# A change to a kernel

A Trainium2 kernel in raw Bass. Each change is traced through the code before it is run; then its result is given, and at the end why.

## The inputs

From the reference program:

~~~python
D_MODEL = 1024
BATCH = 1
SEQ = 512
DEPTH = 1
EPS = 1e-6
CHUNK = 128
SSD_INNER = D_MODEL
SSD_HEADDIM = 64
SSD_HEADS = SSD_INNER // SSD_HEADDIM
SSD_GROUPS = 2
SSD_STATE = 128
SSD_CONV = 4
SSD_CONV_DIM = SSD_INNER + 2 * SSD_GROUPS * SSD_STATE
LRU_WIDTH = D_MODEL
LRU_BLOCKS = 4
LRU_BLOCK = LRU_WIDTH // LRU_BLOCKS
LRU_CONV = 4
LRU_C = 8.0
RET_HEADS = 4
RET_QK_DIM = D_MODEL // (2 * RET_HEADS)
RET_V_DIM = D_MODEL // RET_HEADS
RET_WIDTH = RET_HEADS * RET_V_DIM
ROPE_BASE = 10000.0
FFN_DIM = 3 * D_MODEL
FFN_CONV = 3
N_BRANCHES = 3
IN_SPLITS = (SSD_INNER, SSD_CONV_DIM, SSD_HEADS, LRU_WIDTH, LRU_WIDTH,
             RET_HEADS * RET_QK_DIM, RET_HEADS * RET_QK_DIM, RET_WIDTH, RET_WIDTH,
             N_BRANCHES * D_MODEL)
IN_PROJ_DIM = sum(IN_SPLITS)
DEPTH_2 = 2
N_A_LAYERS = DEPTH_2 // 2
N_B_LAYERS = DEPTH_2 - N_A_LAYERS
D_FF = 2816
FFN_HALF = 0.5
MEM_TOKENS = 256
MEM_HEADS = 4
MEM_HEAD_DIM = 64
MEM_WIDTH = MEM_HEADS * MEM_HEAD_DIM
def setup_inputs(seed=0):
    out = dict(first_inputs(seed))
    for name, value in second_inputs(seed + 1).items():
        if name != "x":
            out[name + "_2"] = value
    return out
def setup_inputs(seed=0):
    import zlib
    import numpy as np
    out = dict(_drawn_inputs(seed))
    spreads = {}
    factors = {'ssd_conv_b': 2.708,
     'ssd_norm': 3.94,
     'lru_b_a': 8.0,
     'lru_b_i': 8.0,
     'norm_ffn': 2.726,
     'ffn_conv_b': 3.8,
     'mem_norm_g_2': 8.0,
     'g_mem_q_2': 8.0,
     'g_mem_k_2': 8.0,
     'g_q_lora_2': 8.0,
     'g_q_nope_2': 8.0,
     'g_q_rope_2': 8.0,
     'kv_norm_g_2': 8.0,
     'g_ckv_2': 8.0,
     'g_k_nope_2': 8.0,
     'g_k_rope_2': 8.0}
    for name, (base, spread) in spreads.items():
        noise = np.random.default_rng([zlib.crc32(name.encode()), seed]).standard_normal(out[name].shape)
        drawn = base * np.exp(spread * noise) if base else spread * noise
        out[name] = __import__('jax').numpy.asarray(drawn.astype(out[name].dtype))
    for name, factor in factors.items():
        out[name] = (out[name] * factor).astype(out[name].dtype)
    return out
~~~

## The kernel

This version passes the check below. Parts that the changes do not touch are left out, as marked.

~~~python
from contextlib import ExitStack
import numpy as np
import concourse.bass as bass
from concourse import mybir
F32 = mybir.dt.float32
F32R = mybir.dt.float32r
I32 = mybir.dt.int32
ALU = mybir.AluOpType
ACT = mybir.ActivationFunctionType
AX = mybir.AxisListType
P = 128
S = 512
D = 1024
DT = D // P
CH = S // P
EPS = 1e-6
KB = 8
# ... lines 18 to 21 left out
H = S // 2
KH = KB // 2
# ... lines 24 to 57 left out
ST, PANELS = schedule()
# ... lines 59 to 63 left out
PAIRED = [q // 2 + KH * (q % 2) for q in range(DT)]
# ... lines 65 to 103 left out
class PairedHeads:
    def __init__(self, sems, pairs, chunks, u0, t0, keys, scale, probs, p_tok, stat, cat):
        (self.scored, self.max_ready, self.exp_done, self.prob_ready, self.pt_done, self.pt_copied, self.pv_done,
         self.pv_taken) = sems
        self.pairs, self.chunks, self.u0, self.t0, self.keys, self.scale = pairs, chunks, u0, t0, keys, scale
# ... lines 109 to 122 left out
    def columns(self, k, side, which, e=None):
# ... lines 124 to 145 left out
def build(nc, A, out):
    with ExitStack() as ctx:
        def sb(stack, name, shape, dt=F32):
            return stack.enter_context(nc.sbuf_tensor(name, shape, dt))
        def sem(name):
            return ctx.enter_context(nc.semaphore(name))
# ... lines 152 to 155 left out
        h_hi = sb(ctx, "h_hi", [P, DT, S], F32R)
        h_lo = sb(ctx, "h_lo", [P, DT, S], F32R)
        x = sb(ctx, "x", [P, DT, S])
        stage = sb(ctx, "stage", [P, 2, S])
        tmp = sb(ctx, "tmp", [P, 4, S])
        cpad = sb(ctx, "cpad", [P, 2, S + 4])
        acc = sb(ctx, "acc", [P, S])
        rstd = sb(ctx, "rstd", [P, S])
# ... lines 164 to 168 left out
        with ExitStack() as one:
# ... lines 170 to 173 left out
            with ExitStack() as r1:
# ... lines 175 to 178 left out
                grown2 = sb(r1, "grown", [P, 2, S])
                b_tok = sb(r1, "b_tok", [P, SSD_GROUPS, CH - 1, P])
                tok = sb(r1, "tok", [P, 4, CH * SSD_HEADS])
            with ExitStack() as r1:
                qk = sb(r1, "qk", [P, DT, S])
                v_tok = sb(r1, "v_tok", [P, CH, D])
                sgl = sb(r1, "sgl", [P, DT, S])
            with ExitStack() as r1:
                x_in = sb(r1, "x_in", [P, DT, S])
                mg_hi = sb(r1, "mg_hi", [P, DT, S], F32R)
                mg_lo = sb(r1, "mg_lo", [P, DT, S], F32R)
            r1 = one.enter_context(ExitStack())
            sb(r1, "region1", [P, 3 * DT, S])
# ... lines 192 to 212 left out
        with ExitStack() as two:
# ... lines 214 to 222 left out
            with ExitStack() as m:
                rsv_hi = sb(m, "rsv_hi", [P, KH, 3 * H], F32R)
                rsv_lo = sb(m, "rsv_lo", [P, KH, 3 * H], F32R)
# ... lines 226 to 229 left out
            with ExitStack() as m:
                sb(m, "rsv_pad", [P, 2 * KH, 3 * H])
# ... lines 232 to 264 left out
        square_slot = [tmp[:, j] for j in range(4)] + [stage[:, j] for j in range(2)] + [acc[:]]
# ... lines 266 to 273 left out
        rope_in = [cpad[:, 0, 4:], cpad[:, 1, 4:], stage[:, 0], stage[:, 1]]
        rope2, angle, turns = cpad[:, :, 4:], ckv[:, 0], ckv[:, 1]
        ret_out = [[stage[:, 0], stage[:, 1]], [cpad[:, 0, 4:], cpad[:, 1, 4:]]]
        x_squares = [tmp[:, k] for k in range(4)] + [stage[:, k] for k in range(2)] + [acc[:], spare[:, 0]]
        by_token = lambda ap: ap.rearrange("p a (b n) -> p (a b) n", n=MEM)
        mem1_hi, mem1_lo = by_token(h_hi[:, 4:8]), by_token(h_lo[:, 4:8])
# ... lines 280 to 282 left out
        mem_vt1 = rstd[:].rearrange("p (a n) -> p a n", n=MEM)
        cq_hi, cq_lo = h_hi[:, 0:3], h_lo[:, 0:3]
        left, right = slice(0, H), slice(H, S)
        RAW_OF = {"b11": 0, "b21": 1, "t1": 2, "t3": 3, "c": 4, "t2": 5, "t4": 6}
        HIGH_OF = {"b11": 0, "b21": 1, "t1": 2, "t2": 3, "c": 4, "t3": 5, "t4": 6}
# ... lines 288 to 294 left out
        def unit_high(kind):
            at = 2 * (ST["wo0"].n + 4) + HIGH_OF[kind]
            return w_hi[:, at // 2 % HL, S * (at % 2):S * (at % 2) + S]
        def unit_bank(p, which):
            t = ST["wo0"].t + KH
            return ps[:, ((t % BANKS, (t + 1) % BANKS, (t + 2) % BANKS), ((t + 3) % BANKS, AUX + 2, AUX + 3))[p][which], 0:H]
        gated_tile = [gated_a[:, k] if k < 18 else gated_b[:, k - 18] for k in range(UNITS)]
        rsv_rooms = [r[:].rearrange("p k n -> p (k n)")[:, S * j:S * j + S] for r in (rsv_hi, rsv_lo) for j in range(3 * KH // 2)]
        gated_hi = Parts([pairs_a_low[:, j] for j in range(7)] + [pairs_b_low[:, j] for j in range(2)]
                         + rsv_rooms + [pairs_b_low[:, 2]])
# ... lines 305 to 310 stand in the diff
            def __init__(self, first, last):
                self.first, self.last = first, last
            def __getitem__(self, at):
                return self.first[:, at[1]] if at[1] < H2 else self.last[:, at[1] - H2]
        warm_set = sem("warm_set")
        gain_loaded = sem("gain_loaded")
        ones_loaded = sem("ones_loaded")
        const_loaded = sem("const_loaded")
        head_hi = sem("head_hi")
# ... lines 320 to 336 left out
        posted = sem("posted")
# ... lines 338 to 419 left out
        p1_done = sem("p1_done")
# ... lines 421 to 425 left out
        z_made = sem("z_made")
        z_squared = sem("z_squared")
        sums_made = sem("sums_made")
        x_high = sem("x_high")
        x_low = sem("x_low")
# ... lines 431 to 474 left out
        def vcol(name, c, i=None, step=0):
            return col(vec, VCOL[name] + c, i, step)
# ... lines 477 to 508 left out
        def _(sp):
# ... lines 510 to 533 left out
            def unit_load(u, i=None):
# ... lines 535 to 542 left out
                sp.dma_start(unit_raw("t1", p), src[:, 0:S]).then_inc(t1_loaded[p], 16)
# ... lines 544 to 559 left out
            for t in range(DT):
                sp.wait_ge(posted, last.s + t + 1)
# ... lines 562 to 564 left out
        def _(pool):
            def split_run(run):
# ... lines 567 to 571 left out
                def beside(n):
# ... lines 573 to 576 left out
                    nc.gpsimd.tensor_tensor(by_tile(w_hi[:, n % HL]), by_tile(raw[:, n % RAW]),
                                            by_tile(w_hi[:, n % HL]).bitcast(F32), ALU.subtract).then_inc(lo_by_pool, 1)
# ... lines 579 to 594 left out
            pool.wait_ge(posted, ST["br0"].s + 8)
# ... lines 596 to 599 left out
            for c in range(DT):
                pool.wait_ge(posted, ST["br2"].s + c + 1)
                k = c // 2 + RET_HEADS * (c % 2)
                pool.dma_start(x_in[:, k], A["x"][:, k]).then_inc(x_again[k], 16)
            pool.wait_ge(posted, ST["s0a_out"].s + 8)
# ... lines 605 to 608 left out
            def unit_sums(u, i=None):
# ... lines 610 to 612 left out
                pool.dma_start(unit_raw("t1", p), src[:, 2 * S:3 * S], accum_op=ALU.add).then_inc(t1_summed[p], 16)
# ... lines 614 to 623 left out
            pool.wait_ge(posted, ST["s1a_out"].s + 8)
# ... lines 625 to 631 left out
        def _(pe):
# ... lines 633 to 885 left out
            def y_carried(p):
                g = p // 4
                pe.wait_ge(state_taken, (CH - 1) * (g + 1))
                if p >= 5:
                    pe.wait_ge(posted, st.s + p - 1)
                elif p:
                    pe.wait_ge(posted, st.s + p)
# ... lines 893 to 971 left out
            def g_gemm(j):
                tile_part(st.n + g_panel(j), st.t + g_tile(j), h_hi, h_lo, 0, 1, KB)
            def gate2_gemm(c):
                tile_part(st.n + gate2_panel(c), st.t + gate2_tile(c), h_hi, h_lo, 0, 1, KB)
# ... lines 976 to 992 left out
            gemm("br2", br_hi, br_lo, (posted, lambda k: ST["ret"].s + k + 1), groups=(0, 1))
            gemm("wo", mg_hi, mg_lo, (posted, lambda k: ST["br2"].s + k + 1))
            gemm("f1_in", h_hi, h_lo, new_x("wo"), in_second=late_sum)
            gemm("f1_out", mid1_hi, mid1_lo, (posted, lambda k: ST["f1_in"].s + k + 1), F1)
            def ffn(name, ready, two=False, h=(h_hi, h_lo), mid=(mid_hi, mid_lo)):
                gemm(name + "_in", *h, ready, in_second=lambda: late_sum(two))
                gemm(name + "_out", *mid, (posted, lambda k: ST[name + "_in"].s + k + 1), F2)
# ... lines 1000 to 1006 left out
            def conv_part(st, j, ready=None, middle=None):
                tile_part(st.n + j, st.t + j, h_hi, h_lo, 0, 1, KB, ready=ready, between=(KB // 2, middle) if middle else None)
# ... lines 1009 to 1012 left out
            for j in range(2):
                tile_part(ST["qm0"].n + j, ST["qm0"].t + j, h_hi, h_lo, 0, 1, KB)
# ... lines 1015 to 1053 left out
            gemm("wo0", cat_hi, cat_lo, (posted, lambda k: ST["conv0"].s + min(k, CONV_T - 1) + 1),
                 more=(mem_first.pv_taken, lambda k: k - CONV_T + 1 if k >= CONV_T else 0), groups=(0, 1))
            def half_products(kind, x, u, which, first, ks=range(KH)):
                hi, lo, tile, col0 = X_OF[x]
                dst, cols = unit_bank(u % 2, which), slice(col0, col0 + H)
                for k in ks:
                    sl = slice(P * k, P * k + P)
                    w1, w0 = unit_high(kind)[:, sl], unit_low(kind, u % 2)[:, sl]
                    x1, x0 = hi[:, tile + k, cols], lo[:, tile + k, cols]
                    start = first and k == 0
                    nc.tensor.matmul(dst, w1, x1, start=start, stop=False, skip_group_check=not first)
                    nc.tensor.matmul(dst, w1, x0, start=False, stop=False, skip_group_check=not first)
                    mm = nc.tensor.matmul(dst, w0, x1, start=False, stop=k == KH - 1, skip_group_check=not first)
                return mm
            Z1, Z2, Z3 = range(3)
            def fourth(u, i=None):
                pe.wait_ge(t4_low, at(u + 1, i, 2))
                pe.wait_ge(c22_taken, at(u + 1, i, 2))
                half_products("t4", "a22", u, Z1, False).then_inc(p4_done, 1)
            def from_sixth(u, i=None, middle=None):
                pe.wait_ge(t2_low, at(u + 1, i, 2))
                pe.wait_ge(p1_copied, at(u + 1, i, 2))
                half_products("t2", "s2", u, Z1, False).then_inc(p6_done, 1)
# ... lines 1077 to 1080 left out
                half_products("c", "v4", u, Z3, True).then_inc(p3_done, 1)
                pe.wait_ge(t3_low, at(u + 1, i, 2))
                pe.wait_ge(e_taken, at(u + 1, i, 2))
                half_products("t3", "s3", u, Z1, False).then_inc(p7_done, 1)
            def unit(u, i=None):
                pe.wait_ge(b_low, at(u + 1, i, 2))
                if u >= 2:
                    pe.wait_ge(c21_taken, at(u - 1, i, 2))
                else:
                    pe.wait_ge(drained, ST["wo0"].t + DT)
                half_products("b11", "a11", u, Z1, True).then_inc(p1_done, 1)
                if u >= 2:
                    pe.wait_ge(c12_taken, at(u - 1, i, 2))
                half_products("b21", "a12", u, Z3, True).then_inc(p2_done, 1)
                fourth(u - 1, i)
                pe.wait_ge(t1_low, at(u + 1, i, 2))
# ... lines 1097 to 1114 stand in the diff
                half_products("t1", "r1", 0, Z2, True, (KH - 1,)).then_inc(p5_done, 1)
                pe.wait_ge(x_low, 4 * KH)
                from_sixth(0, middle=late_sum)
            first_unit()
            unit(1)
            with pe.Fori(0, 8) as i:
                for u in (2, 3):
                    unit(u, i)
            for u in range(18, UNITS):
                unit(u)
            pe.wait_ge(c21_taken, UNITS - 1)
            gemm("s0b_out", gated_hi, gated_lo, (mid_split, lambda k: k + 1), F2, between=(KH, lambda: fourth(UNITS - 1)))
            gemm("s1a_in0", h_hi, h_lo, new_x("s0b_out"), in_second=late_sum)
# ... lines 1128 to 1132 left out
            gemm("s1a_in", h_hi, h_lo)
# ... lines 1134 to 1142 left out
            gemm("s1a_out", mid_hi, mid_lo, (posted, lambda k: ST["s1a_in0"].s + k + 1), F2, during=latent_key)
            st = ST["mla_in"]
            for j in range(5):
                tile_part(st.n + j, st.t + j, h_hi, h_lo, 0, 1, KB, ready=new_x("s1a_out") if j == 0 else None)
# ... lines 1147 to 1287 left out
        def _(act):
            norms, aux = [0], [0]
            def high(n, i=None, step=0):
# ... lines 1291 to 1296 left out
                nc.scalar.activation(w_hi[:, n % HL], raw[:, r], ACT.Copy).then_inc(hi_ready, 1)
            def split(n, i=None, step=0):
                high(n + 1, i, step)
            def drain(n, t, dst, i=None, step=0, tstep=0, func=ACT.Copy, rows=slice(0, P), cols=S, bias=0.0, scale=1.0, src=None):
                act.wait_ge(panel_done, at(n + 1, i, step))
                src = bank(t) if src is None else src
                nc.scalar.activation(dst, src[rows, 0:cols], func, bias=bias, scale=scale).then_inc(drained, 1)
            def stage_slot(s, i=None, step=0):
                if s >= 2:
                    act.wait_ge(posted, at(s - 1, i, step))
                return stage[:, s % 2]
            def gemm(name, dst, func=ACT.Copy, parts=1, groups=None, during=None):
                st = ST[name]
                def body(i, o):
                    for b in range(4):
# ... lines 1312 to 1316 left out
                        if n < PANELS - 1 or i is not None:
                            drain(n, st.t + 4 * o + b, dst(4 * o + b, i), i, 4 * parts, 4, func)
# ... lines 1319 to 1339 left out
            def round_root(r):
# ... lines 1341 to 1343 left out
                nc.scalar.activation(rows_rstd[r % 2][:, 0:w], ps[0:96, AUX + (aux[0] - 1) % 4, 0:w], ACT.Sqrt, bias=eps_col[0:96],
                                     scale=1.0 / (P if by_head(r) else 64)).then_inc(rows_rooted, 1)
# ... lines 1346 to 1354 left out
            def memory_root():
                aux[0] += 1
                act.wait_ge(aux_done, aux[0])
                nc.scalar.activation(mem_root, ps[:, AUX + (aux[0] - 1) % 4, 0:MEM], ACT.Sqrt, bias=eps_col,
                                     scale=1.0 / D).then_inc(mem_rms, 1)
# ... lines 1360 to 1376 left out
            nc.scalar.activation(w_hi[:, 0, 0:HEAD], raw[:, 0, 0:HEAD], ACT.Copy).then_inc(head_hi, 1)
            act.wait_ge(gain_loaded, 16)
            for k in range(DT):
                act.wait_ge(x_loaded[k // 2], 16)
                nc.scalar.activation(u_hi[:, k], x[:, k], ACT.Copy, scale=vcol("norm_mix", k)).then_inc(u_cast, 1)
                if k == 0:
                    nc.scalar.activation(w_hi[:, 0, HEAD:], raw[:, 0, HEAD:], ACT.Copy).then_inc(hi_ready, 1)
# ... lines 1384 to 1391 left out
            nc.scalar.activation(small[0:16, 8:9], vcol("ssd_a_log", 0)[0:16], ACT.Exp).then_inc(sp_exp, 1)
# ... lines 1393 to 1398 left out
            for j in range(DT):
# ... lines 1400 to 1402 left out
                nc.scalar.activation(xb_hi[:, j], xb[:, j], ACT.Copy).then_inc(xb_cast, 1)
# ... lines 1404 to 1407 left out
                if j:
                    drain(st.n + j - 1, st.t + j - 1, sg[:, j - 1], func=ACT.Sigmoid)
            drain(st.n + DT - 1, st.t + DT - 1, sg[:, DT - 1], func=ACT.Sigmoid)
# ... lines 1411 to 1414 left out
            for b in range(LRU_BLOCKS):
                n, t = st.n + 3 * b, st.t + 6 * b
                split(n + 2)
                for m in range(2):
                    j = 2 * b + m
                    if b:
                        act.wait_ge(posted, st.s + 2 * b - 1 + m)
                    for g in range(2):
                        drain(n, t + 2 * m + g, tmp[:, m + 2 * g], func=ACT.Tanh, bias=half_bias[g][:, j:j + 1], scale=0.5,
                              src=lru_bank(b, 2 * m + g))
                    act.wait_ge(drained, t + 2 * m + 1)
                    nc.scalar.activation((acc, rstd)[m][:], tmp[:, m], ACT.Exp, bias=neg_rate[:, j:j + 1],
                                         scale=neg_rate[:, j:j + 1])
                    nc.scalar.activation(tmp[:, m], tmp[:, m], ACT.Tanh, bias=half_rate[:, j:j + 1],
                                         scale=half_rate[:, j:j + 1]).then_inc(lru_gate, 1)
                split(n + 3)
                for m in range(2):
                    act.wait_ge(lru_gate, 4 * b + m + 1)
                    nc.scalar.activation(spare[:, m], tmp[:, m], ACT.Sqrt, scale=0.25).then_inc(lru_gate, 1)
                for j in range(2):
                    drain(n + 1 + j, t + 4 + j, stage_slot(st.s + 2 * b + j), func=ACT.Gelu_apprx_tanh,
# ... lines 1436 to 1444 left out
            def xbc_body(i, o):
                for b in range(4):
                    c = 4 * o + b
                    split(st.n + c + 2, i, 4)
                    drain(st.n + c, st.t + c, pad_of(c, i), i, 4, 4)
# ... lines 1450 to 1459 left out
            drain(n, t, decay[0:16, 0], func=ACT.Identity, rows=slice(0, 16), bias=vcol("ssd_dt_bias", 0)[0:16])
            st = ST["br1"]
            for j in range(DT):
# ... lines 1463 to 1467 left out
                drain(st.n + j, st.t + j, stage_slot(st.s + j))
# ... lines 1469 to 1473 left out
            act.wait_ge(posted, ST["br1"].s + DT)
            def gate_out(j):
                drain(st.n + j, st.t + (j if j < 2 else 2 * j - 1), sg[:, j])
            def pair_out(p):
                dst = stage_slot(st.s + p)
                act.wait_ge(y_done, 2 * p + 2)
                nc.scalar.activation(dst, bank(st.t + (2 + 2 * p if p < DT - 2 else DT + p)), ACT.Copy).then_inc(drained, 1)
            gate_out(0)
            for hd in range(SSD_HEADS):
# ... lines 1483 to 1490 left out
                nc.scalar.activation(decay[:, hd % 4], decay[:, hd % 4], ACT.Exp, scale=-1.0).then_inc(decay_done, 1)
                p, rows = hd // 2, slice(SSD_P * (hd % 2), SSD_P * (hd % 2) + SSD_P)
                if p >= 4:
                    act.wait_ge(posted, st.s + p - 3)
# ... lines 1495 to 1536 left out
            for j in range(DT):
                split(st.n + j + 1)
                if j == 2:
                    act.wait_ge(posted, ST["br0"].s + 8)
                if j >= 4:
                    act.wait_ge(roped, j // 2 - 1)
                drain(st.n + j, st.t + j, rope_in[j % 4])
            st = ST["ret"]
            def g_drain(j):
                k = st.n + g_panel(j)
                split(k + 1)
                drain(k, st.t + g_tile(j), sgl[:, j], func=ACT.Silu)
            def gate2_drain(c):
                k = st.n + gate2_panel(c)
                split(k + 1)
                drain(k, st.t + gate2_tile(c), qk[:, c // 2 + 4 * (c % 2)], func=ACT.Sigmoid)
            def ret_drains(hd):
                act.wait_ge(roped, 4)
                if hd >= 2:
                    act.wait_ge(posted, st.s + 2 * hd - 2)
                for j in range(2):
                    act.wait_ge(ret_done, 2 * hd + j + 1)
                    nc.scalar.activation(ret_out[hd % 2][j], bank(st.t + ret_tile(hd, j)), ACT.Copy).then_inc(drained, 1)
            def ret_root(hd):
                if hd:
                    act.wait_ge(posted, st.s + 2 * hd)
# ... lines 1563 to 1636 left out
            def half_high(kind, high, u, i=None):
                nc.scalar.activation(unit_high(kind), unit_raw(kind, u % 2), ACT.Copy).then_inc(high, 1)
            def high_b(u, i=None):
                act.wait_ge(b_loaded[u % 2], at(16 * (u // 2 + 1), i, 16))
                if u:
                    act.wait_ge(p2_done, at(u, i, 2))
                first = 2 * (ST["wo0"].n + 4)
                nc.scalar.activation(w_hi[:, first // 2 % HL].rearrange("p (a n) -> p a n", n=S), (pairs_b if u % 2 else pairs_a)[:, 0:2],
                                     ACT.Copy).then_inc(b_high, 1)
            def high_t1(u, i=None):
                act.wait_ge(t1_summed[u % 2], at(16 * (u // 2 + 1), i, 16))
                if u:
                    act.wait_ge(p5_done, at(u, i, 2))
                half_high("t1", t1_high, u)
            def high_t2(u, i=None):
                act.wait_ge(t2_made, at(u + 1, i, 2))
                if u:
                    act.wait_ge(p6_done, at(u, i, 2))
                half_high("t2", t2_high, u)
            def high_c(u, i=None):
                act.wait_ge(c_loaded[u % 2], at(16 * (u // 2 + 1), i, 16))
                if u:
                    act.wait_ge(p3_done, at(u, i, 2))
                half_high("c", c_high, u)
            def high_t3(u, i=None):
                act.wait_ge(t3_summed[u % 2], at(16 * (u // 2 + 1), i, 16))
                if u:
                    act.wait_ge(p7_done, at(u, i, 2))
                half_high("t3", t3_high, u)
# ... lines 1666 to 1668 left out
                    act.wait_ge(p4_done, at(u, i, 2))
                half_high("t4", t4_high, u)
            def unit_gate(u, i=None):
                if u:
                    act.wait_ge(c21_taken, at(u + 1, i, 2))
                else:
                    act.wait_ge(gate_scaled, 1)
                nc.scalar.activation(tmp[:, u % 2], tmp[:, u % 2], ACT.Silu).then_inc(gate_done, 1)
            def halved(q):
# ... lines 1678 to 1684 stand in the diff
                act.wait_ge(sums_made, 3 * k + 3)
                nc.scalar.activation(rsv_hi[:, k, S:S + H], tmp[:, 3, left], ACT.Copy).then_inc(x_high, 1)
            st = ST["wo0"]
# ... lines 1688 to 1733 stand in the diff
            high_c(1)
            def unit(u, i=None):
                high_t3(u, i)
                first_copied(u, i)
                high_b(u + 1, i)
                if u == 1:
                    act.wait_ge(p4_done, 1)
                    nc.scalar.activation(tmp[:, 0, right], unit_bank(0, 0), ACT.Copy).then_inc(c21_taken, 1)
                high_t4(u, i)
                unit_gate(u - 1, i)
                fifth_copied(u, i)
                high_t1(u + 1, i)
                high_t2(u + 1, i)
                high_c(u + 1, i)
# ... lines 1748 to 1753 left out
            def gated_high(first, last):
                for k in range(first, last):
                    act.wait_ge(mid_made, k + 1)
                    nc.scalar.activation(gated_hi[:, k], gated_tile[k], ACT.Copy).then_inc(mid_high, 1)
            u, st = UNITS - 1, ST["s0b_out"]
            high_t3(u)
# ... lines 1760 to 1765 left out
            fifth_copied(u)
# ... lines 1767 to 1784 left out
            def latent_roots(c, part):
                if (c, part) == (1, 2):
                    latent_root(rstd[:], 2 * P)
# ... lines 1788 to 1800 left out
            for g in range(3):
# ... lines 1802 to 1810 left out
                for m in range(4):
# ... lines 1812 to 1816 left out
                    nc.scalar.activation((q_nope if m % 2 else k_nope)[:, hd], bank(st.t + 4 * g + m), ACT.Copy)\
# ... lines 1818 to 1823 left out
            def v_copies(first):
                for hd in range(first, first + 2):
                    act.wait_ge(v_turned, hd + 1)
                    nc.scalar.activation(v_mla[:, :, P * hd:P * hd + P],
                                         bank(st.t + V_TILE[hd]).rearrange("p (c n) -> p c n", n=P), ACT.Copy)\
                        .then_inc(drained, 1)
            def uq_drain(g, first=0):
                for k in range(2 * g + first, min(2 * g + 2, 9)):
                    drain(st.n + UQ_PANEL[g], st.t + UQ_TILE[k], q_rope[:, k - 2] if 2 <= k < 5 else q_nope[:, k if k < 2 else k - 3])
            def mem1_drain(j):
                drain(st.n + MEM1_PANEL[j], st.t + MEM1_TILE[j], mem_k1[:, j], cols=MEM)
# ... lines 1835 to 1863 left out
            drain(st.n + UQ_PANEL[2], st.t + UQ_TILE[4], q_rope[:, 2])
# ... lines 1865 to 1894 left out
        def _(dve):
# ... lines 1896 to 1898 left out
            def done(ins):
                steps.up(ins)
                dve.wait_ge(dve_step, steps.value())
            def split(n, i=None, step=0):
                if n >= PANELS or split_by_pool(n):
                    return
                dve.wait_ge(hi_ready, at(n + 1, i, step))
                v.tensor_tensor(lows(n), raw[:, n % RAW], w_hi[:, n % HL].bitcast(F32), ALU.subtract)\
                    .then_inc(lo_ready, 1)
# ... lines 1908 to 1914 left out
            def drained_tile(t, i=None, step=0):
                dve.wait_ge(drained, at(t + 1, i, step))
            def x_gemm(name, post, nsteps, parts=1, groups=None, during=None):
                st = ST[name]
                split(st.n + 1)
                def body(i, o):
                    for b in range(4):
# ... lines 1922 to 1926 left out
                        if st.n + c * parts + parts < PANELS or i is not None:
                            drained_tile(st.t + c, i, 4)
# ... lines 1929 to 1935 left out
            def gemm(name, post, nsteps, parts=1, groups=None, before=None):
                st = ST[name]
                def body(i, o):
                    for b in range(4):
                        for part in range(parts):
                            split(st.n + (4 * o + b) * parts + part + 1, i, 4 * parts)
                        if post:
                            drained_tile(st.t + 4 * o + b, i, 4)
# ... lines 1944 to 1964 left out
            def scaled(n, t, dst, i=None, step=0, scale=rstd[:]):
                dve.wait_ge(panel_done, at(n + 1, i, step))
                v.tensor_tensor(dst, bank(t), scale, ALU.mult).then_inc(drained, 1)
# ... lines 1968 to 2047 left out
            def residual(scale, name, gain, base=None, to=(h_hi, h_lo), old=None, rooted=False):
                st = ST[name]
                def post(c, i):
                    whole_out = gain is None and i is None and c == DT - 1
                    src = bank(st.t + c) if whole_out else stage[:, (st.s + c) % 2]
                    xt = pick(x, c, i, 4)
# ... lines 2054 to 2061 left out
                    if gain is None:
                        ins.then_inc(posted, 1)
# ... lines 2064 to 2068 left out
            v.memset(h_hi[:, 0].bitcast(F32), 1.0).then_inc(warm_set, 1)
# ... lines 2070 to 2075 left out
            for k in range(DT):
                dve.wait_ge(x_loaded[k // 2], 16)
                dve.wait_ge(u_cast, k + 1)
                v.scalar_tensor_tensor(out=u_lo[:, k], in0=x[:, k], scalar=vcol("norm_mix", k), in1=u_hi[:, k].bitcast(F32),
                                       op0=ALU.mult, op1=ALU.subtract).then_inc(u_ready, 1)
# ... lines 2081 to 2107 left out
            drained_to = [acc[:], cpad[:, 0, 4:], cpad[:, 1, 4:], stage[:, 0], stage[:, 1], spare[:, 0], spare[:, 1], tmp[:, 0]]
# ... lines 2109 to 2119 left out
            def lru_low(c):
                dve.wait_ge(xb_cast, c + 1)
                v.tensor_tensor(xb_lo[:, c], xb[:, c], xb_hi[:, c].bitcast(F32), ALU.subtract).then_inc(conv_done, 1)
# ... lines 2123 to 2154 left out
            for b in range(LRU_BLOCKS):
# ... lines 2156 to 2165 left out
                for m in range(2):
# ... lines 2167 to 2172 left out
                    drained_tile(t + 4 + m)
# ... lines 2174 to 2184 left out
            drained_tile(ST["dt"].t)
# ... lines 2186 to 2195 left out
            def br1_tiles(first, last):
                st = ST["br1"]
                for c in range(first, last):
                    split(st.n + c + 1)
                    drained_tile(st.t + c)
                    v.tensor_tensor(x[:, c], sg[:, c], stage[:, (st.s + c) % 2], ALU.mult).then_inc(posted, 1)
# ... lines 2202 to 2219 left out
            v.tensor_tensor(tail, whole_chunk, acs_tok, ALU.subtract).then_inc(aux_used, 1)
# ... lines 2221 to 2249 left out
            def pair_in(p):
# ... lines 2251 to 2254 left out
                drained_tile(st.t + (2 + 2 * p if p < DT - 2 else DT + p))
                done(v.scalar_tensor_tensor(out=y, in0=y, scalar=vcol("ssd_d", p), in1=stage[:, (st.s + p) % 2],
                                            op0=ALU.mult, op1=ALU.add))
                v.tensor_tensor(y[:, P:S], y[:, P:S], late, ALU.add).then_inc(posted, 1)
# ... lines 2259 to 2283 left out
            def next_branch(name, split_out=False, gate=lambda c, i: pick(sg, c, i, 4)):
                def post(c, i):
# ... lines 2286 to 2291 left out
                    else:
                        ins.then_inc(posted, 1)
# ... lines 2294 to 2334 left out
            def ret_squares(hd):
                clear_acc()
                for j in range(2):
                    drained_tile(st.t + ret_tile(hd, j))
                    square_sum(ret_out[hd % 2][j], acc_ready if j else None, scratch=spare[:, 0])
                dve.wait_ge(acc_ready, hd + 1)
            def ret_scaled(hd):
                for j in range(2):
                    k, y = 2 * hd + j, spare[:, j]
                    drained_tile(st.t + g_tile(k))
# ... lines 2345 to 2370 left out
            def two_halves(name, first_half, mid, first=None, scale=rstd[:], behind=None):
                st = ST[name]
                early = EARLY.get(name, 0)
                def body(i, o):
                    for pr in range(2):
# ... lines 2376 to 2390 left out
                        drained_tile(t + 1, i, 4)
# ... lines 2392 to 2395 left out
            def f1_conv(n, t, c, g, i):
                cv = CV["f1_in"] + c
                scaled(n, t, cpad[:, cv % 2, 4:], i, 4)
                drained_tile(t, i, 4)
# ... lines 2400 to 2405 left out
            def unnormed(c, i):
                xt, z, final, gain = pick(x, c, i, 4), tmp[:, 2], vcol("norm_final", c, i, 4), gain2(0, 0)(c, i)
# ... lines 2408 to 2427 left out
            def last_normed(c, i):
                xt = pick(x, c, i, 4)
                done(v.scalar_tensor_tensor(out=xt, in0=xt, scalar=vcol("norm_final", c, i, 4), in1=rstd[:],
                                            op0=ALU.mult, op1=ALU.mult))
            def swiglu(name, first=None, scale=rstd[:], behind=None, cut=None):
# ... lines 2433 to 2437 left out
                repeat(dve, name, 4, two_halves(name, lambda n, t, c, g, i: scaled(n, t, g, i, 4, scale), mid,
                                                first, scale, behind), (steps, 4), first is not None, cut)
            def ffn(name, gain, first=reciprocal_root, scale=rstd[:], behind=None, cut=None, old=None, during=None):
                swiglu(name + "_in", first, scale, behind, cut)
# ... lines 2442 to 2451 left out
            def memory_lo(l, mem, hi, lo, tiles):
                for k in tiles:
                    dve.wait_ge(mem_cast, 8 * l + k + 1)
                    v.scalar_tensor_tensor(out=lo[:, k], in0=mem[:, k], scalar=vcol("mem_norm_g_2", 8 * l + k),
                                           in1=hi[:, k].bitcast(F32), op0=ALU.mult, op1=ALU.subtract).then_inc(h_ready, 1)
# ... lines 2457 to 2469 left out
            def memory_gain(which, l):
                return [vcol(f"g_mem_{which}_2", l)]
            ffn("s0a", gain2(0, 1), two_roots, spare[:, 1], last_root, old=last_normed)
            gc, conv = tmp[:, 0], tmp[:, 1]
            def conv_part(st, j, part, head):
# ... lines 2475 to 2480 left out
                scaled(st.n + p, st.t + p, stage[:, part - 1])
                drained_tile(st.t + p)
                if part == 1:
                    done(v.tensor_tensor(cpad[:, j % 2, 4:], gc, stage[:, 0], ALU.mult))
                    convolve(conv, cpad[:, j % 2], 3, lambda k, c, i, s: vcol("conv_w_2", CONV_T * k + c, i, s), None,
                             j, None, 0, None, 2)
                else:
                    done(v.tensor_tensor(conv, conv, stage[:, 1], ALU.mult))
                    halves(cat_hi[:, j], cat_lo[:, j], conv, posted)
# ... lines 2490 to 2529 left out
            def half_low(kind, high, low, u, i=None):
                dve.wait_ge(high, at(u + 1, i, 2))
                v.tensor_tensor(unit_low(kind, u % 2), unit_raw(kind, u % 2), unit_high(kind).bitcast(F32), ALU.subtract)\
                    .then_inc(low, 1)
            def low_b(u, i=None):
                both, low = (pairs_b, pairs_b_low) if u % 2 else (pairs_a, pairs_a_low)
                dve.wait_ge(t4_made, at(u + 1, i, 2))
                dve.wait_ge(b_high, at(u + 1, i, 2))
                v.tensor_tensor(low[:, 0:2], both[:, 0:2], w_hi[:, (ST["wo0"].n + 4) % HL].rearrange(
                    "p (a n) -> p a n", n=S).bitcast(F32), ALU.subtract).then_inc(b_low, 1)
            def low_t1(u, i=None):
                dve.wait_ge(t2_made, at(u + 1, i, 2))
                half_low("t1", t1_high, t1_low, u, i)
            def low_t2(u, i=None):
                dve.wait_ge(t4_made, at(u + 1, i, 2))
                half_low("t2", t2_high, t2_low, u, i)
            def low_t3(u, i=None):
                half_low("t3", t3_high, t3_low, u, i)
            def low_t4(u, i=None):
                half_low("t4", t4_high, t4_low, u, i)
            def low_c(u, i=None):
                dve.wait_ge(t2_made, at(u + 1, i, 2))
                half_low("c", c_high, c_low, u, i)
            def sum_t2(u, i=None):
                p = u % 2
                dve.wait_ge(t1_summed[p], at(16 * (u // 2 + 1), i, 16))
                dve.wait_ge(c_loaded[p], at(16 * (u // 2 + 1), i, 16))
                v.tensor_tensor(unit_raw("t2", p), unit_raw("t1", p), unit_raw("c", p), ALU.add).then_inc(t2_made, 1)
            def sum_t4(u, i=None):
                p = u % 2
                dve.wait_ge(b_loaded[p], at(16 * (u // 2 + 1), i, 16))
                dve.wait_ge(t2_made, at(u + 1, i, 2))
                v.tensor_tensor(unit_raw("t4", p), unit_raw("t2", p), unit_raw("b21", p), ALU.add).then_inc(t4_made, 1)
            st = ST["wo0"]
            def halved_sums(q):
# ... lines 2565 to 2581 stand in the diff
                dve.wait_ge(x_high, 4 * k + 3)
                v.tensor_tensor(rsv_lo[:, k, 0:S], tmp[:, 2], rsv_hi[:, k, 0:S].bitcast(F32), ALU.subtract).then_inc(x_low, 1)
                dve.wait_ge(x_high, 4 * k + 4)
                v.tensor_tensor(rsv_lo[:, k, S:S + H], tmp[:, 3, left], rsv_hi[:, k, S:S + H].bitcast(F32), ALU.subtract)\
                    .then_inc(x_low, 1)
            def squares_added(q):
                dve.wait_ge(z_squared, q + 1)
                done(v.tensor_tensor(acc[:], acc[:], cpad[:, q % 2, 4:], ALU.add)) if q < DT - 1 else \
# ... lines 2590 to 2616 stand in the diff
                p = u % 2
                dve.wait_ge(p1_copied, at(u + 1, i, 2))
                dve.wait_ge(p2_done, at(u + 1, i, 2))
                v.tensor_tensor(tmp[:, p, left], tmp[:, p, left], unit_bank(p, 2), ALU.add).then_inc(c11_taken, 1)
            def between_right(u, i=None):
                p = u % 2
                dve.wait_ge(p5_copied, at(u + 1, i, 2))
                dve.wait_ge(p6_done, at(u + 1, i, 2))
                v.tensor_tensor(stage[:, p, left], stage[:, p, right], unit_bank(p, 0), ALU.subtract).then_inc(e_taken, 1)
            def second_right(u, i=None):
                p = u % 2
                dve.wait_ge(p7_done, at(u + 1, i, 2))
                v.tensor_tensor(stage[:, p, right], stage[:, p, right], unit_bank(p, 0), ALU.subtract).then_inc(c22_taken, 1)
            def first_right(u, i=None):
# ... lines 2631 to 2633 left out
                v.tensor_tensor(stage[:, p, left], stage[:, p, left], unit_bank(p, 2), ALU.add).then_inc(c12_taken, 1)
            def left_scaled(u, i=None):
                p = u % 2
                dve.wait_ge(c11_taken, at(u + 1, i, 2))
                v.tensor_tensor(tmp[:, p, left], tmp[:, p, left], rstd[:, left], ALU.mult)
            def second_left(u, i=None):
                p = u % 2
                dve.wait_ge(p4_done, at(u + 1, i, 2))
                v.tensor_tensor(tmp[:, p, right], unit_bank(p, 0), rstd[:, right], ALU.mult).then_inc(c21_taken, 1)
            def unit_mid(u, i=None):
                p = u % 2
                dve.wait_ge(gate_done, at(u + 1, i, 2))
                dve.wait_ge(c12_taken, at(u + 1, i, 2))
# ... lines 2647 to 2660 stand in the diff
            done(v.reciprocal(rstd[:, left], rstd[:, left]))
            first_left(1)
            first_right(0)
            left_scaled(1)
            done(v.reciprocal(rstd[:, right], rstd[:, right]))
            dve.wait_ge(c21_taken, 1)
            v.tensor_tensor(tmp[:, 0], tmp[:, 0], rstd[:], ALU.mult).then_inc(gate_scaled, 1)
            low_t4(1)
            between_right(1)
            sum_t2(2)
            sum_t4(2)
            unit_mid(0)
            low_b(2)
            low_t1(2)
            low_t2(2)
            low_c(2)
            def unit(u, i=None):
                second_right(u - 1, i)
                low_t3(u, i)
# ... lines 2680 to 2683 left out
                sum_t2(u + 1, i)
                sum_t4(u + 1, i)
                unit_mid(u - 1, i)
                low_t4(u, i)
                between_right(u, i)
                low_b(u + 1, i)
                low_t1(u + 1, i)
                low_t2(u + 1, i)
                low_c(u + 1, i)
# ... lines 2693 to 2697 left out
            def gated_low(first, last):
                for k in range(first, last):
                    dve.wait_ge(mid_high, k + 1)
                    v.tensor_tensor(gated_lo[:, k], gated_tile[k], gated_hi[:, k].bitcast(F32), ALU.subtract).then_inc(mid_split, 1)
            u, st = UNITS - 1, ST["s0b_out"]
            second_right(u - 1)
            low_t3(u)
# ... lines 2705 to 2713 left out
            between_right(u)
            gated_low(3, 7)
            second_right(u)
# ... lines 2717 to 2728 left out
            def rotary_angle():
                dve.wait_ge(side_loaded, 64)
                done(v.tensor_copy(angle, krope[:, 0].bitcast(I32)))
                done(v.tensor_scalar(angle, angle, vcol("inv_freq", 0), None, ALU.mult))
            def rotary_turns(quarter):
                done(v.tensor_scalar(turns, angle, 1.0 / (2 * np.pi), quarter, ALU.mult, ALU.add))
                done(v.tensor_scalar(turns, turns, magic, magic, ALU.add, ALU.subtract))
# ... lines 2736 to 2756 left out
            def kv_input(c):
                for k in range(2 * c, 2 * c + 2):
                    times_gain(h2_hi[:, k], h2_lo[:, k], x[:, k], vcol("kv_norm_g_2", k), h_ready)
# ... lines 2760 to 2766 left out
            v.tensor_tensor(tmp[top, 2], bank(t)[low], rstd[low], ALU.mult)
            v.tensor_tensor(krope[top, 0], bank(t)[top], rstd[top], ALU.mult).then_inc(drained, 1)
            drained_tile(t)
# ... lines 2770 to 2900 left out
def weight_stream(I):
# ... lines 2902 to 2923 left out
    gb, gc, xt, qm = (panels_of(cw[:, a:b]) for a, b in ((0, n), (n, 2 * n), (2 * n, 3 * n), (3 * n, 3 * n + 256)))
# ... lines 2925 to 2972 left out
    I = {k: np.asarray(a) for k, a in inputs.items()}
# ... lines 2974 to 2977 left out
        I[name] = np.concatenate([I[name].reshape(-1), np.zeros(P - SSD_HEADS, np.float32)])
    for name in ("g_mem_q_2", "g_mem_k_2", "g_q_rope_2", "g_k_rope_2"):
        I[name] = np.repeat(I[name].reshape(-1, 1, 64), 2, 1)
# ... lines 2981 to 2994 left out
~~~

## The check

Each version is built for the chip and then run in the instruction-level simulator with its race detector on. The run must end, and the outputs must be finite and agree with the reference within bounds. A version can fail by a data race, a semaphore race, a deadlock, NaN or inf, wrong values, a read of memory that it has not written, or a refusal by the build. The simulator fills memory that was never written with NaN and refuses most reads of bytes that still belong to an earlier tile.

## Change 1, to the kernel above

~~~diff
--- before.py
+++ after.py
@@ -305,6 +305,8 @@
         gated_lo = Parts([gated_a_low[:, k] if k < 18 else gated_b_low[:, k - 18] for k in range(UNITS)])
         X_OF = {"a11": (h_hi, h_lo, 0, 0), "s3": (h_hi, h_lo, 0, H), "a12": (h_hi, h_lo, KH, 0), "a22": (h_hi, h_lo, KH, H),
                 "r1": (rsv_hi, rsv_lo, 0, 0), "s2": (rsv_hi, rsv_lo, 0, H), "v4": (rsv_hi, rsv_lo, 0, 2 * H)}
+        def z_room(q):
+            return tmp[:, 1] if q % 2 else rstd[:] if q // 2 % 2 else tmp[:, 0]
         H2 = F2 - DT
         h2_hi, h2_lo = mid_hi[:, H2:], mid_lo[:, H2:]
         class Joined:
@@ -1097,18 +1099,18 @@
                 half_products("t1", "r1", u, Z2, True).then_inc(p5_done, 1)
                 from_sixth(u, i)
             def first_unit():
-                t = ST["wo0"].t
+                t, most = ST["wo0"].t, range(KH - 1)
                 pe.wait_ge(b_low, 1)
                 pe.wait_ge(drained, t + KH + 1)
-                pe.wait_ge(x_low, 4 * KH - 3)
-                half_products("b11", "a11", 0, Z1, True).then_inc(p1_done, 1)
+                pe.wait_ge(x_low, 4 * KH - 4)
+                half_products("b11", "a11", 0, Z1, True, most)
                 pe.wait_ge(drained, t + KH + 2)
-                pe.wait_ge(x_low, 4 * KH - 6)
-                half_products("b21", "a12", 0, Z3, True, range(KH - 1))
+                half_products("b21", "a12", 0, Z3, True, most)
                 pe.wait_ge(t1_low, 1)
                 pe.wait_ge(drained, t + KH + 3)
-                pe.wait_ge(x_low, 4 * KH - 5)
-                half_products("t1", "r1", 0, Z2, True, range(KH - 1))
+                half_products("t1", "r1", 0, Z2, True, most)
+                pe.wait_ge(x_low, 4 * KH - 3)
+                half_products("b11", "a11", 0, Z1, True, (KH - 1,)).then_inc(p1_done, 1)
                 pe.wait_ge(x_low, 4 * KH - 2)
                 half_products("b21", "a12", 0, Z3, True, (KH - 1,)).then_inc(p2_done, 1)
                 pe.wait_ge(x_low, 4 * KH - 1)
@@ -1678,7 +1680,7 @@
                 k = q // 2
                 if q % 2 == 0:
                     act.wait_ge(sums_made, 3 * k + 1)
-                    nc.scalar.activation(h_hi[:, k], tmp[:, 0], ACT.Copy).then_inc(x_high, 1)
+                    nc.scalar.activation(h_hi[:, k], z_room(q), ACT.Copy).then_inc(x_high, 1)
                     return
                 act.wait_ge(sums_made, 3 * k + 2)
                 nc.scalar.activation(rsv_hi[:, k, 0:S], tmp[:, 2], ACT.Copy).then_inc(x_high, 1)
@@ -1688,46 +1690,48 @@
             def gained(q):
                 c = PAIRED[q]
                 act.wait_ge(posted, st.s + q + 1)
-                nc.scalar.activation(tmp[:, q % 2], x[:, c], ACT.Copy, scale=vcol("norm_g_2", 16 + c)).then_inc(z_made, 1)
+                nc.scalar.activation(z_room(q), x[:, c], ACT.Copy, scale=vcol("norm_g_2", 16 + c)).then_inc(z_made, 1)
                 if q % 2:
                     act.wait_ge(z_made, q + 1)
-                    nc.scalar.activation(h_hi[:, c], tmp[:, 1], ACT.Copy).then_inc(x_high, 1)
+                    nc.scalar.activation(h_hi[:, c], z_room(q), ACT.Copy).then_inc(x_high, 1)
             def squared(q):
                 nc.scalar.activation(cpad[:, q % 2, 4:], x[:, PAIRED[q]], ACT.Square).then_inc(z_squared, 1)
-            for q in range(DT):
-                if q < DT - 2:
-                    split(st.n + q + 1)
-                elif q == DT - 2:
-                    high_b(0)
-                    high_t1(0)
-                    high_t2(0)
-                else:
-                    high_c(0)
-                    high_t3(0)
-                if q:
-                    halved(q - 1)
-                drain(st.n + q, st.t + q, stage_slot(st.s + q))
-                gained(q)
-                if q < DT - 1:
-                    squared(q)
             def first_copied(u, i=None):
                 p = u % 2
                 act.wait_ge(p1_done, at(u + 1, i, 2))
                 if u >= 2:
                     act.wait_ge(mid_made, at(u - 1, i, 2))
-                else:
+                elif u:
                     act.wait_ge(x_low, 4 * KH - 2)
                 nc.scalar.activation(tmp[:, p, left], unit_bank(p, 0), ACT.Copy).then_inc(p1_copied, 1)
             def fifth_copied(u, i=None):
                 p = u % 2
                 act.wait_ge(p5_done, at(u + 1, i, 2))
                 nc.scalar.activation(stage[:, p, right], unit_bank(p, 1), ACT.Copy).then_inc(p5_copied, 1)
+            for q in range(DT):
+                drain(st.n + q, st.t + q, stage_slot(st.s + q))
+                if q < DT - 2:
+                    split(st.n + q + 1)
+                elif q == DT - 2:
+                    high_b(0)
+                if q % 2:
+                    halved(q - 1)
+                gained(q)
+                if q < DT - 1:
+                    squared(q)
+                if q and q % 2 == 0:
+                    halved(q - 1)
+                if q == DT - 2:
+                    high_t1(0)
+                    high_t2(0)
             halved(DT - 1)
             first_copied(0)
+            high_c(0)
             squared(DT - 1)
+            high_t3(0)
+            fifth_copied(0)
+            high_b(1)
             high_t4(0)
-            high_b(1)
-            fifth_copied(0)
             high_t1(1)
             high_t2(1)
             root()
@@ -2565,17 +2569,19 @@
                 k = q // 2
                 dve.wait_ge(z_made, q + 1)
                 if q % 2 == 0:
-                    v.tensor_tensor(tmp[:, 0, right], tmp[:, 0, left], tmp[:, 0, right], ALU.subtract).then_inc(sums_made, 1)
+                    z = z_room(q)
+                    v.tensor_tensor(z[:, right], z[:, left], z[:, right], ALU.subtract).then_inc(sums_made, 1)
                     return
-                done(v.scalar_tensor_tensor(out=tmp[:, 2, right], in0=tmp[:, 0, right], scalar=-1.0, in1=tmp[:, 1, right],
+                z = z_room(q - 1)
+                done(v.scalar_tensor_tensor(out=tmp[:, 2, right], in0=z[:, right], scalar=-1.0, in1=tmp[:, 1, right],
                                             op0=ALU.mult, op1=ALU.subtract))
-                v.tensor_tensor(tmp[:, 2, left], tmp[:, 2, right], tmp[:, 0, left], ALU.add).then_inc(sums_made, 1)
+                v.tensor_tensor(tmp[:, 2, left], tmp[:, 2, right], z[:, left], ALU.add).then_inc(sums_made, 1)
                 v.tensor_tensor(tmp[:, 3, left], tmp[:, 2, right], tmp[:, 1, left], ALU.add).then_inc(sums_made, 1)
             def halved_lows(q):
                 k = q // 2
                 if q % 2 == 0:
                     dve.wait_ge(x_high, 4 * k + 1)
-                    v.tensor_tensor(h_lo[:, k], tmp[:, 0], h_hi[:, k].bitcast(F32), ALU.subtract).then_inc(x_low, 1)
+                    v.tensor_tensor(h_lo[:, k], z_room(q), h_hi[:, k].bitcast(F32), ALU.subtract).then_inc(x_low, 1)
                     return
                 dve.wait_ge(x_high, 4 * k + 2)
                 v.tensor_tensor(h_lo[:, KH + k], tmp[:, 1], h_hi[:, KH + k].bitcast(F32), ALU.subtract).then_inc(x_low, 1)
@@ -2590,27 +2596,27 @@
                     v.tensor_tensor(acc[:], acc[:], cpad[:, q % 2, 4:], ALU.add).then_inc(tile_squared, DT)
             split(st.n + 1)
             for q in range(DT):
+                if q == DT - 1:
+                    halved_sums(q - 1)
+                    low_t2(0)
+                drained_tile(st.t + q)
+                xt = x[:, PAIRED[q]]
+                v.tensor_tensor(xt, xt, stage[:, (st.s + q) % 2], ALU.add).then_inc(posted, 1)
+                if 0 < q < DT - 1:
+                    halved_sums(q - 1)
                 if q < DT - 2:
                     split(st.n + q + 2)
                 elif q == DT - 2:
                     low_b(0)
-                else:
-                    low_t1(0)
-                    low_t2(0)
-                if q in (2, 4):
-                    sum_t2(q // 2 - 1)
+                if q in (1, 3):
+                    sum_t2(q // 2)
                 if q:
-                    halved_sums(q - 1)
                     squares_added(q - 1)
                     halved_lows(q - 1)
-                if q in (2, 4):
-                    sum_t4(q // 2 - 1)
-                if q == DT - 1:
-                    low_c(0)
-                    low_t3(0)
-                drained_tile(st.t + q)
-                xt = x[:, PAIRED[q]]
-                v.tensor_tensor(xt, xt, stage[:, (st.s + q) % 2], ALU.add).then_inc(posted, 1)
+                if q in (1, 3):
+                    sum_t4(q // 2)
+                if q == DT - 2:
+                    low_t1(0)
             halved_sums(DT - 1)
             halved_lows(DT - 1)
             def first_left(u, i=None):
@@ -2647,14 +2653,16 @@
                 tile = gated_tile[u] if i is None else pick(gated_a, u, i, 2)
                 v.tensor_tensor(tile, tmp[:, p], stage[:, p], ALU.mult).then_inc(mid_made, 1)
             first_left(0)
+            low_c(0)
             squares_added(DT - 1)
+            low_t3(0)
+            between_right(0)
+            low_b(1)
             low_t4(0)
-            low_b(1)
-            between_right(0)
             low_t1(1)
+            second_right(0)
             low_t2(1)
             low_c(1)
-            second_right(0)
             low_t3(1)
             dve.wait_ge(rms_done, norms[0] + 1)
             norms[0] += 1
~~~

### Trace

1. The hunks in order.
- `z_room(q)` is new: odd q gives `tmp[:, 1]`, q = 2 and 6 give `rstd[:]`, q = 0 and 4 give `tmp[:, 0]`.
- PE `first_unit`: `b11`, `b21` and `t1` each run k = 0..2 first, then k = 3. The `x_low` waits and the place of `p1_done` change.
- ACT `halved` reads `z_room(q)`.
- ACT: `gained` writes `z_room(q)`. The loop puts `drain` first and halves afterwards. `first_copied(0)` loses its `x_low` wait, and the `high_*` calls move.
- DVE `halved_sums` and `halved_lows` use `z_room`.
- The DVE loop adds the tile before `halved_sums(q-1)`, and `sum_t2`/`sum_t4` move from q = 2, 4 to q = 1, 3.
- The DVE tail reorders `low_*`, `between_right(0)` and `second_right(0)`.

2. PE counts. Each pair k raises `x_low` four times: `h_lo[k]`, `h_lo[KH+k]`, then two writes of `rsv_lo`. With KH = 4, `x_low` ≥ 12 means pairs 0..2 are complete, which covers every moving operand of k = 0..2 in all three products. Then 13 covers `h_lo[3]` for `b11`, 14 covers `h_lo[7]` for `b21`, and 15 covers `rsv_lo[:, 3, 0:S]` for `t1`. The high halves precede these, because each low waits on `x_high`.

3. Does splitting `b11` break its sum? `start = first and k == 0` clears once, at k = 0, and `stop=k == KH - 1` falls in the later call. Z1, Z3 and Z2 are banks t, t+2 and t+1 (mod BANKS). The Trainium skill's PSUM page states that `first_mm` clears only the bank it writes, so three open groups in three banks do not disturb each other. `p1_done` sits on k = 3, so `first_copied(0)` reads a finished sum.

4. Loop by hand, q = 0. ACT runs `drain(0)`, `split(n+1)`, and `gained(0)`, which waits for `posted` s+1, then `squared(0)`. DVE waits for the drain, adds, posts, and splits n+2. No cycle.
q = 1: DVE adds and posts tile 1, and `halved_sums(0)` (`z_made` ≥ 1) gives `sums_made` 1. ACT has drained tile 1, so `halved(0)` gives `x_high` 1 and `gained(1)` gives 2. DVE `halved_lows(0)` needs 1.
q = 2: DVE posts, and `halved_sums(1)` reaches `sums_made` 3. ACT runs `gained(2)` into `rstd`, `squared(2)`, then `halved(1)`, giving `x_high` 4, which `halved_lows(1)` needs. Each counter keeps the order its waits assume.
q = 7: DVE runs `halved_sums(6)` (`z_made` 7, from ACT's q = 6) and `low_t2(0)` before the drain wait. `high_t2(0)` ended ACT's q = 6, so it is available. The loop closes without a hang.

5. Does PE get its panels? ACT's `split(st.n+q+1)` is high(n+q+2) at q, after `drain(q)`. Panel q+1 needs high n+q+1, made at q-1. DVE splits n+q+2 at q. The last panel, n+7, is split by both at q = 5.

6. Is `tmp[:, 1]` overwritten early? `gained(3)` waits for `posted` s+4, and DVE posts that after `halved_sums(1)` and `halved_lows(1)` in iteration 2. VectorE's queue is strict FIFO per the skill, and `halved_lows(1)` has waited for ACT as well. `tmp[:, 0]`: `gained(4)` follows `posted` s+5, behind the last reader, `halved_sums(1)`. `rstd`: `gained(6)` follows s+7, behind `halved_sums(3)` in iteration 4.

7. `tmp[:, 2]` and `tmp[:, 3]`: `halved_sums(2k+1)` overwrites them in iteration 2k+2, while `halved_lows(2k-1)` in iteration 2k waited for `x_high` 4(k-1)+4, so ACT's copies are finished. The in-place `z[:, right]` reaches the later `halved_sums` only after the `x_high` wait in `halved_lows(2k)`. That wait follows ACT's wait on `sums_made`, so the same-engine read is ordered.

8. Is `rstd` free? Its earlier use is `scaled` in `conv_part` on DVE, ahead of the wo0 adds, so `posted` s+3 orders it. `mem_vt1` is a view of `rstd`; its users are not printed. The `mem1_*` views sit in `h_hi[:, 4:8]` and `h_lo[:, 4:8]`, which the wo0 part rewrites here, and `mem1_drain` stands in the latent part, so that use looks later. At the end `root()` needs the last readers, `halved_lows(6)` and `halved_sums(7)`, to be done. `late_sum` feeds it behind `tile_squared`, raised by `squares_added(7)`, which is issued after both on DVE. Overwriting is ordered, assuming the unprinted `root` waits on the sum as `memory_root` does.

9. The removed wait in `first_copied(0)`, which writes `tmp[:, 0, left]`: the even tile of pair 3 now lives in `rstd`, and the last user of `tmp[:, 0]` is `halved_sums(5)` in DVE's q = 6. ACT passed `posted` s+8 in `gained(7)`, so it is finished. For u = 1 the wait for 14 stays, and `halved_lows(7)` on `tmp[:, 1]` raises 14.

10. `cpad`: `squared(q)` follows `posted` s+q+1, and `squares_added(q-2)` ran in iteration q-1 with `done`. `squared(7)` writes slot 1, read last by `squares_added(5)`.

11. `w_hi` slots: b uses panel n+4's slot, t1/t2 n+5's, c/t3 n+6's, t4 n+7's. All are now written after `drain(6)` or later, and c, t3 and t4 after `drain(7)`, so those panels are done. Second-unit writes wait on `p2_done` and `p5_done`, and `p2_done` is behind k = 3 of `b11` in PE order.

12. Tail for a cycle. ACT: `first_copied(0)` (`p1_done`), `high_c(0)`, `squared(7)`, `high_t3(0)`, `fifth_copied(0)` (`p5_done`), `high_b(1)`, `high_t4(0)`, `high_t1(1)`, `high_t2(1)` (`p6_done`), `root()`, `high_c(1)`.
DVE: `first_left(0)` (`p1_copied`, `p2_done`), `low_c(0)`, `squares_added(7)`, `low_t3(0)`, `between_right(0)` (`p5_copied`, `p6_done`), then `second_right(0)` (`p7_done`).
PE: p1, p2, p5, then t2 after `t2_low` and `p1_copied`, giving p6. `late_sum` needs `squares_added(7)`, which needs only p1 and p2. Then come c, and t3 after `t3_low` and `e_taken`, giving p7. `low_t3(1)` waits for ACT's `unit(1)`, whose `high_t3(1)` needs p7. Every wait points back.

13. `sum_t2(0)` now comes before `split(st.n+4)` on DVE instead of after it. Could its load depend on that split through a raw slot? RAW and the unit loads' waits are left out. The `posted` counts at both calls are as before (s+2 and s+4). A closed cycle is not shown by printed lines.

14. Stage: `fifth_copied(0)` writes `stage[:, 0, right]` after `posted` s+8, so the adds have read both slots. `z_room` operands are fp32 SBUF views of [P, 512], legal on ACT and DVE.

15. Weighing: no printed line yields a fault. The riskiest access is the `rstd` write in `gained(2)` and `gained(6)`, closed by `act.wait_ge(posted, st.s + q + 1)` before it, and by `squares_added(DT - 1)` ahead of the root. The residue is the earlier `sum_t2` against unseen load waits, a possible hang. A pass is forecast.

Verdict before the run: it passes the check (chance of passing: 80 in 100).

### Result

The version passed the check. It also gave the right result on a Trainium2 chip.

## Why change 1 passed

A near version failed with a data race:

~~~text
RaceCondition: Single-core race (core 0)
READ(h_hi) without proper synchronization with prior op WRITE(h_hi) which is Activation instruction #712, but this READ is only synchronized with Activation instructions through #710.
Prior Instruction I-12904 : ACT Activation wait:S[sums_made]>=1 out=[dt.float32r@h_hi_set:[[4096, 128], [1, 512]]] in=[dt.float32@tmp_set:[[2048, 128], [1, 512]], 0, 1, 0] func=ActivationFunctionType.Copy  update:S[x_high]++1
[cut]
~~~

From that version to this one:

~~~diff
--- before.py
+++ after.py
@@ -1715,11 +1715,11 @@
                 elif q == DT - 2:
                     high_b(0)
-                else:
+                if q % 2:
                     halved(q - 1)
                 gained(q)
                 if q < DT - 1:
                     squared(q)
-                    if q:
-                        halved(q - 1)
+                if q and q % 2 == 0:
+                    halved(q - 1)
                 if q == DT - 2:
                     high_t1(0)
~~~

The fragile place is the order of two increments of the one counter `x_high`. For pair k, DVE's `halved_lows` reads the even tile's `h_hi[:, k]` after `dve.wait_ge(x_high, 4 * k + 1)`. That count stands for this write only if ACT's `halved(q - 1)` raises it before the odd `gained(q)` raises it for `h_hi[:, KH + k]`.

The passing loop ensures this with `if q % 2: halved(q - 1)` ahead of `gained(q)`. At q = 1, `halved(0)` makes `x_high` 1 and `gained(1)` makes it 2.

In the near version, q = 1, 3 and 5 ran `gained(q)`, `squared(q)`, then `halved(q - 1)`. The count of 1 then came from the copy of `h_hi[:, 4]`. The message matches: the unsynchronized write is ACT #712, waiting on `sums_made` ≥ 1 and raising `x_high`, which is `halved(0)`. The read is ordered only through #710, likely `gained(1)`'s copy, with `squared(1)` between. The reader is cut from the message; it is likely `halved_lows(0)`.

Deciding rule, from the code and matched by the message: where one engine's compute instructions raise a counter, a counted wait on it covers a write that itself raises it only if that write's increment falls within the count.

In the printed lines, `gained`'s wait for `posted` s+q+1 orders each new write into `z_room`. The later overwrite of `rstd` is ordered by `squares_added(DT - 1)` standing behind the last readers, if the left-out `root` waits as step 8 assumes.

The trace in hindsight. The forecast was right. Step 4 decided it: at q = 1 it has `halved(0)` raise `x_high` to 1 and `gained(1)` to 2, the order the near version broke, though the step does not name the hazard of swapping them. Step 1's summary that the DVE loop adds the tile before `halved_sums(q-1)` does not hold at q = 7, where `halved_sums(6)` runs before the add; step 4 has that trip right. The recounts hold: `x_low` 12 to 15, `x_high` 4 after `halved(1)`, and `sum_t2` after `posted` s+2 and s+4 both before and after the change.

Step 8 rested on left-out lines for `mem_vt1` and `root`, and step 13 on the unseen loads. The pass shows no race or hang there in the run; the chip's right result adds no proof about ordering.

To carry over. When calls that raise one shared semaphore are reordered on an engine, recount which write each increment stands for at the first odd and even trips, and compare it with the tile that each numeric wait goes on to read.
